# Splitting the MoE expert weight loads into smaller DMAs, with a bound on how many the sync engine keeps in flight

A Trainium2 kernel in raw Bass, reviewed for correctness before it was run.

## The reference

~~~python
import jax, jax.numpy as jnp
from jax import lax
import numpy as np
D_MODEL = 1024
BATCH = 1
SEQ = 512
DEPTH = 1
D_MIX = D_MODEL
M_HEADS = 4
M_HEAD_DIM = 128
D_MLSTM = M_HEADS * M_HEAD_DIM
D_GMLP = D_MIX - D_MLSTM
G_GROUPS = 4
G_DIM = D_GMLP // G_GROUPS
CHUNK = 128
CONV_K = 4
N_EXPERTS = 32
TOP_K = 4
D_FF = D_MODEL
SWIGLU_LIMIT = 7.0
SWIGLU_ALPHA = 1.702
MOE_BLOCK = 128
EPS = 1e-6
PROJ_SIZES = (D_MLSTM, D_MLSTM, D_MLSTM, D_MLSTM, M_HEADS, M_HEADS, D_GMLP, D_GMLP)
D_PROJ = sum(PROJ_SIZES)
kernel_name = "hybrid_mlstm_gmlp_moe"
def rms_norm(x, gain):
    xf = x.astype(jnp.float32)
    y = xf * lax.rsqrt(jnp.mean(xf * xf, axis=-1, keepdims=True) + EPS)
    return (y * gain).astype(x.dtype)
def layer_norm(x, gain):
    xf = x.astype(jnp.float32)
    mu = jnp.mean(xf, axis=-1, keepdims=True)
    xc = xf - mu
    y = xc * lax.rsqrt(jnp.mean(xc * xc, axis=-1, keepdims=True) + EPS)
    return (y * gain).astype(x.dtype)
def causal_dwconv(x, w):
    S = x.shape[1]
    xp = jnp.pad(x, ((0, 0), (CONV_K - 1, 0), (0, 0)))
    y = xp[:, 0:S] * w[0]
    for j in range(1, CONV_K):
        y = y + xp[:, j:j + S] * w[j]
    return y
def mlstm_chunkwise(q, k, v, i_pre, f_pre):
    B, S, H, DH = q.shape
    nc = S // CHUNK
    out_dtype = q.dtype
    def chunks(t):
        return t.astype(jnp.float32).reshape(B, nc, CHUNK, H, DH).transpose(0, 3, 1, 2, 4)
    q = chunks(q)
    k = chunks(k) * (DH ** -0.5)
    v = chunks(v)
    log_i = i_pre.astype(jnp.float32).reshape(B, nc, CHUNK, H).transpose(0, 3, 1, 2)
    log_f = jax.nn.log_sigmoid(f_pre.astype(jnp.float32)).reshape(B, nc, CHUNK, H).transpose(0, 3, 1, 2)
    b = jnp.cumsum(log_f, axis=-1)
    b_last = b[..., -1]
    g = b_last[..., None] - b + log_i
    m_loc = jnp.max(g, axis=-1)
    w_loc = jnp.exp(g - m_loc[..., None])
    C_loc = jnp.einsum('bhcs,bhcsv,bhcsk->bhcvk', w_loc, v, k)
    n_loc = jnp.einsum('bhcs,bhcsk->bhck', w_loc, k)
    def step(carry, inp):
        C, n, m = carry
        Cl, nl, ml, bl = inp
        m_new = jnp.maximum(bl + m, ml)
        a = jnp.exp(bl + m - m_new)
        c = jnp.exp(ml - m_new)
        C_new = a[..., None, None] * C + c[..., None, None] * Cl
        n_new = a[..., None] * n + c[..., None] * nl
        return (C_new, n_new, m_new), (C, n, m)
    init = (jnp.zeros((B, H, DH, DH), jnp.float32),
            jnp.zeros((B, H, DH), jnp.float32),
            jnp.zeros((B, H), jnp.float32))
    xs = (jnp.moveaxis(C_loc, 2, 0), jnp.moveaxis(n_loc, 2, 0),
          jnp.moveaxis(m_loc, 2, 0), jnp.moveaxis(b_last, 2, 0))
    _, (C_prev, n_prev, m_prev) = lax.scan(step, init, xs)
    C_prev = jnp.moveaxis(C_prev, 0, 2)
    n_prev = jnp.moveaxis(n_prev, 0, 2)
    m_prev = jnp.moveaxis(m_prev, 0, 2)
    causal = jnp.tril(jnp.ones((CHUNK, CHUNK), dtype=bool))
    D = jnp.where(causal, b[..., :, None] - b[..., None, :] + log_i[..., None, :], -jnp.inf)
    a_inter = b + m_prev[..., None]
    m = jnp.maximum(a_inter, jnp.max(D, axis=-1))
    W = jnp.exp(D - m[..., None]) * jnp.einsum('bhctd,bhcsd->bhcts', q, k)
    inter = jnp.exp(a_inter - m)
    num = (jnp.einsum('bhcts,bhcsv->bhctv', W, v)
           + inter[..., None] * jnp.einsum('bhcvk,bhctk->bhctv', C_prev, q))
    den = jnp.sum(W, axis=-1) + inter * jnp.einsum('bhck,bhctk->bhct', n_prev, q)
    h = num / jnp.maximum(jnp.abs(den), jnp.exp(-m))[..., None]
    return h.transpose(0, 2, 3, 1, 4).reshape(B, S, H, DH).astype(out_dtype)
def spatial_gating(u, vg, ln_gain, w_spatial, b_spatial, out_gain):
    B, S, _ = u.shape
    nc = S // CHUNK
    u = jax.nn.gelu(u)
    vg = layer_norm(jax.nn.gelu(vg), ln_gain)
    vc = vg.reshape(B, nc, CHUNK, G_GROUPS, G_DIM)
    causal = jnp.tril(jnp.ones((CHUNK, CHUNK), dtype=bool))
    w = jnp.where(causal[None], w_spatial, 0.0)
    mixed = jnp.einsum('gts,bcsgd->bctgd', w, vc) + b_spatial.T[:, :, None]
    return rms_norm(u * mixed.reshape(B, S, D_GMLP), out_gain)
def hybrid_mixer(xn, w_in, conv_qk, b_igate, b_fgate, mlstm_norm_gain,
                 gmlp_ln_gain, w_spatial, b_spatial, gmlp_out_gain, w_out):
    B, S, _ = xn.shape
    proj = xn @ w_in
    splits = np.cumsum(PROJ_SIZES)[:-1].tolist()
    q, k, v, o, ig, fg, u, vg = jnp.split(proj, splits, axis=-1)
    qk = jax.nn.silu(causal_dwconv(jnp.concatenate([q, k], axis=-1), conv_qk))
    q, k = jnp.split(qk, 2, axis=-1)
    heads = lambda t: t.reshape(B, S, M_HEADS, M_HEAD_DIM)
    h = mlstm_chunkwise(heads(q), heads(k), heads(v), ig + b_igate, fg + b_fgate)
    h = layer_norm(h, mlstm_norm_gain)
    h_m = jax.nn.sigmoid(o) * h.reshape(B, S, D_MLSTM)
    h_g = spatial_gating(u, vg, gmlp_ln_gain, w_spatial, b_spatial, gmlp_out_gain)
    return jnp.concatenate([h_m, h_g], axis=-1) @ w_out
def moe_ffn(x, w_router, b_router, w_up, b_up, w_down, b_down):
    T, D = x.shape
    logits = (x @ w_router + b_router).astype(jnp.float32)
    top_logit, top_idx = lax.top_k(logits, TOP_K)
    gate = jax.nn.softmax(top_logit, axis=-1).astype(x.dtype)
    A = T * TOP_K
    flat_e = top_idx.reshape(A)
    flat_tok = jnp.arange(A, dtype=jnp.int32) // TOP_K
    flat_g = gate.reshape(A)
    order = jnp.argsort(flat_e)
    se, stok, sg = flat_e[order], flat_tok[order], flat_g[order]
    counts = jnp.bincount(flat_e, length=N_EXPERTS)
    padded = (counts + MOE_BLOCK - 1) // MOE_BLOCK * MOE_BLOCK
    start = jnp.cumsum(counts) - counts
    pend = jnp.cumsum(padded)
    pstart = pend - padded
    dest = pstart[se] + (jnp.arange(A) - start[se])
    n_blocks = -(-A // MOE_BLOCK) + N_EXPERTS
    nbuf = n_blocks * MOE_BLOCK
    tok_buf = jnp.zeros((nbuf,), jnp.int32).at[dest].set(stok)
    g_buf = jnp.zeros((nbuf,), x.dtype).at[dest].set(sg)
    block_e = jnp.minimum(jnp.searchsorted(pend, jnp.arange(n_blocks) * MOE_BLOCK, side='right'),
                          N_EXPERTS - 1)
    def block_fn(args):
        toks, g, e = args
        xb = x[toks]
        hb = xb @ w_up[e] + b_up[e]
        h_glu, h_lin = jnp.split(hb, 2, axis=-1)
        h_glu = jnp.minimum(h_glu, SWIGLU_LIMIT)
        h_lin = jnp.clip(h_lin, -SWIGLU_LIMIT, SWIGLU_LIMIT)
        act = h_glu * jax.nn.sigmoid(SWIGLU_ALPHA * h_glu) * (h_lin + 1.0)
        return (act @ w_down[e] + b_down[e]) * g[:, None]
    yb = lax.map(block_fn, (tok_buf.reshape(n_blocks, MOE_BLOCK),
                            g_buf.reshape(n_blocks, MOE_BLOCK), block_e))
    return jax.ops.segment_sum(yb.reshape(nbuf, D), tok_buf, num_segments=T)
def setup_inputs(seed: int = 0) -> dict:
    key = jax.random.key(seed)
    ks = jax.random.split(key, 24)
    nrm = lambda k, shape, s: jax.random.normal(k, shape, jnp.float32) * s
    L = DEPTH
    return {
        "x": nrm(ks[0], (BATCH, SEQ, D_MODEL), 1.0),
        "norm1_gain": 1.0 + nrm(ks[1], (L, D_MODEL), 0.05),
        "w_in": nrm(ks[2], (L, D_MODEL, D_PROJ), D_MODEL ** -0.5),
        "conv_qk": nrm(ks[3], (L, CONV_K, 2 * D_MLSTM), CONV_K ** -0.5),
        "b_igate": nrm(ks[4], (L, M_HEADS), 0.1),
        "b_fgate": jnp.linspace(3.0, 6.0, M_HEADS, dtype=jnp.float32)[None] + nrm(ks[5], (L, M_HEADS), 0.1),
        "mlstm_norm_gain": 1.0 + nrm(ks[6], (L, M_HEADS, M_HEAD_DIM), 0.05),
        "gmlp_ln_gain": 1.0 + nrm(ks[7], (L, D_GMLP), 0.05),
        "w_spatial": nrm(ks[8], (L, G_GROUPS, CHUNK, CHUNK), CHUNK ** -0.5),
        "b_spatial": 1.0 + nrm(ks[9], (L, G_GROUPS, CHUNK), 0.1),
        "gmlp_out_gain": 1.0 + nrm(ks[10], (L, D_GMLP), 0.05),
        "w_out": nrm(ks[11], (L, D_MIX, D_MODEL), D_MIX ** -0.5),
        "norm2_gain": 1.0 + nrm(ks[12], (L, D_MODEL), 0.05),
        "w_router": nrm(ks[13], (L, D_MODEL, N_EXPERTS), D_MODEL ** -0.5),
        "b_router": nrm(ks[14], (L, N_EXPERTS), 0.01),
        "w_up": nrm(ks[15], (L, N_EXPERTS, D_MODEL, 2 * D_FF), D_MODEL ** -0.5),
        "b_up": nrm(ks[16], (L, N_EXPERTS, 2 * D_FF), 0.02),
        "w_down": nrm(ks[17], (L, N_EXPERTS, D_FF, D_MODEL), D_FF ** -0.5),
        "b_down": nrm(ks[18], (L, N_EXPERTS, D_MODEL), 0.02),
        "final_gain": 1.0 + nrm(ks[19], (D_MODEL,), 0.05),
    }
def reference(x, norm1_gain, w_in, conv_qk, b_igate, b_fgate, mlstm_norm_gain, gmlp_ln_gain,
              w_spatial, b_spatial, gmlp_out_gain, w_out, norm2_gain, w_router, b_router,
              w_up, b_up, w_down, b_down, final_gain):
    B, S, D = x.shape
    h = x
    for l in range(DEPTH):
        xn = rms_norm(h, norm1_gain[l])
        h = h + hybrid_mixer(xn, w_in[l], conv_qk[l], b_igate[l], b_fgate[l], mlstm_norm_gain[l],
                             gmlp_ln_gain[l], w_spatial[l], b_spatial[l], gmlp_out_gain[l], w_out[l])
        hn = rms_norm(h, norm2_gain[l])
        h = h + moe_ffn(hn.reshape(B * S, D), w_router[l], b_router[l], w_up[l], b_up[l],
                        w_down[l], b_down[l]).reshape(B, S, D)
    return rms_norm(h, final_gain)
_drawn_inputs = setup_inputs
def setup_inputs(seed=0):
    import zlib
    import numpy as np
    out = dict(_drawn_inputs(seed))
    spreads = {}
    factors = {'b_igate': 64.0, 'b_up': 6.246, 'b_down': 7.218}
    for name, (base, spread) in spreads.items():
        noise = np.random.default_rng([zlib.crc32(name.encode()), seed]).standard_normal(out[name].shape)
        drawn = base * np.exp(spread * noise) if base else spread * noise
        out[name] = __import__('jax').numpy.asarray(drawn.astype(out[name].dtype))
    for name, factor in factors.items():
        out[name] = (out[name] * factor).astype(out[name].dtype)
    return out
~~~

## The kernel before

This version passed the check below.

Parts that the change does not touch are left out, as marked.

~~~python
import concourse.bass as bass
from concourse import mybir
from contextlib import ExitStack
f32 = mybir.dt.float32
i32 = mybir.dt.int32
u32 = mybir.dt.uint32
ALU = mybir.AluOpType
ACT = mybir.ActivationFunctionType
AXX = mybir.AxisListType.X
P = 128
T = 512
D = 1024
NT = T // P
NK = D // P
H = 4
HD = 128
DH = H * HD
NE = 32
TOPK = 4
BT = 32
NBMAX = T * TOPK // BT + NE
NROW = (T + BT) * H
QC = D // H
LIMIT = 7.0
ALPHA = 1.702
EPS = 1e-6
BIG = 3.0e38
def hybrid_layer(nc, x, norm1_gain, w_in, conv_qk, b_igate, b_fgate, mlstm_norm_gain, gmlp_ln_gain,
                 w_spatial, b_spatial, gmlp_out_gain, w_out, norm2_gain, w_router, b_router,
                 w_up, b_up, w_down, b_down, final_gain, out):
    ctx = ExitStack()
    with ctx:
        def sb(name, shape, dt=f32):
            return ctx.enter_context(nc.sbuf_tensor(name, shape, dt))
        def sem(name):
            return ctx.enter_context(nc.semaphore(name))
        def sems(name, n):
            return [sem(f"{name}{i}") for i in range(n)]
        hres = nc.dram_tensor("hres", (NROW, QC), f32, kind="Internal").ap()
        hsrow = nc.dram_tensor("hsrow", (NROW, QC), f32, kind="Internal").ap()
        WSZ = 24576
        W = [sb("W0", [P, WSZ]), sb("W1", [P, WSZ])]
        UPH = NK * 2 * 512
        def up_half(par, h):
            return W[par][:, UPH * h:UPH * (h + 1)].rearrange("p (k g c) -> p k g c", k=NK, g=2)
        def down(par):
            return W[par][:, 2 * UPH:3 * UPH].rearrange("p (k n) -> p k n", k=NK)
        ident = sb("ident", [P, P])
# ... lines 49 to 80 left out
        R = W[1]
# ... lines 82 to 84 left out
        WT = R[:, 4096:6144].rearrange("p (c n) -> p c n", c=NT)
        kw = R[:, 6144:7680].rearrange("p (c n) -> p c n", c=3)
        logits = R[:, 7680:7808].rearrange("p (c n) -> p c n", c=NT)
        qkT = R[:, 8216:12312].rearrange("p (f t) -> p f t", f=8)
        osig = R[:, 12312:14360].rearrange("p (c n) -> p c n", c=NT)
        sigtmp = R[:, 12312:13336].rearrange("p (b n) -> p b n", b=2)
        ug = R[:, 14360:16408].rearrange("p (c n) -> p c n", c=NT)
        vg = R[:, 16408:18456].rearrange("p (c n) -> p c n", c=NT)
        G = R[:, 18456:24576]
        xin = G[:, 0:4096].rearrange("p (c n) -> p c n", c=NT)
        cm = [G[0:H, 768 * i:768 * (i + 1)].rearrange("p (c t) -> p c t", c=NT) for i in range(2)]
        Q = G[0:H, 1536:3584].rearrange("p (q c t) -> p q c t", q=4, c=NT)
        bT = G[0:H, 3584:4096].rearrange("p (c t) -> p c t", c=NT)
        mp = G[0:H, 4096:4101]
        Ml = G[0:H, 4104:4108]
        AT = G[:, 0:1024].rearrange("p (b n) -> p b n", b=2)
        ND = G[:, 1024:1540].rearrange("p (h d) -> p h d", h=H)
        Cst = G[:, 1540:2056].rearrange("p (h d) -> p h d", h=H)
        hnT = G[:, 2572:4620].rearrange("p (b k t) -> p b k t", b=2, k=NK)
        negM = G[0:H, 4620:5132].rearrange("p (c t) -> p c t", c=NT)
        wr = G[:, 5136:5392].rearrange("p (k n) -> p k n", k=NK)
        rb = G[:, 5392:5424]
        wg = G[:, 5424:5488].rearrange("p (k n) -> p k n", k=NK)
        sel = G[0:H, 5608:6120].rearrange("p (h t) -> p h t", h=H)
        grp = [W[0][:, 4096 * i:4096 * (i + 1)].rearrange("p (k n) -> p k n", k=NK) for i in range(6)]
        QG, KG, VG, VGG, UG, OG = 4, 5, 0, 1, 2, 3
        wo = W[0][:, 2 * UPH:3 * UPH].rearrange("p (k n) -> p k n", k=NK)
        S = W[0][:, UPH:2 * UPH]
        xres = S[:, 0:4096].rearrange("p (c n) -> p c n", c=NT)
        HT = S[:, 4096:6144].rearrange("p (b k t) -> p b k t", b=2, k=NK)
        HS = S[:, 6144:8192].rearrange("p (b n) -> p b n", b=2)
        vsqj = G[:, 2056:2568]
        sq1k = R[:, 16408:17432]
        wsp_src = ug[:, 0, :].rearrange("p (g s) -> p g s", g=H)
        rows_src = ug[0:60, 1, 0:P]
        st_f = W[0][:, 9216:9220]
        off[0] = 8216
        def r(n):
            off[0] += n
            return R[:, off[0] - n:off[0]]
        v8 = r(32).rearrange("p (c n) -> p c n", c=NT)
        i8 = r(32).bitcast(u32).rearrange("p (c n) -> p c n", c=NT)
        idxf = r(16).rearrange("p (c k) -> p c k", c=NT)
        gate = r(16).rearrange("p (c k) -> p c k", c=NT)
        gsum = r(4)
        grec = r(4)
        OH = r(512).rearrange("p (c k e) -> p c k e", c=NT, k=TOPK)
        OHD = r(512).rearrange("p (c k e) -> p c k e", c=NT, k=TOPK)
        Mk = r(128).rearrange("p (c e) -> p c e", c=NT)
        pos = r(128).rearrange("p (c e) -> p c e", c=NT)
        iota_i = r(96).bitcast(i32)
        iota_f = r(96)
        tokm_i = r(4).bitcast(i32)
        tokm = r(4)
        part_i = r(4).bitcast(i32)
        partf = r(4)
        ones = r(128)
        stri = r(128)
        tre = r(36)
        cnt = r(8)
        cnt_i = cnt.bitcast(i32)
        nbb = r(128)
        bbs = r(36)
        dest = r(16)
        lo, hi = r(16), r(16)
        Ue = r(2048).rearrange("p (a j t) -> p a j t", a=16, j=H)
        Gv = r(3072).rearrange("p (a w g) -> p a w g", a=16, w=2)
        rowf = r(96)
        zrow = r(256)
        B = [ctx.enter_context(nc.psum_tensor(f"B{i}", [P, 512], f32)) for i in range(8)]
        s_x = sems("s_x", NT)
        s_rows, s_wg, s_small, s_wsp, s_wr = sem("s_rows"), sem("s_wg"), sem("s_small"), sem("s_wsp"), sem("s_wr")
        s_grp = sems("s_grp", 6)
        s_wo, s_xres = sem("s_wo"), sem("s_xres")
        s_const = sem("s_const")
        s_xsq, s_xs, s_xT, s_xTe = sem("s_xsq"), sem("s_xs"), sem("s_xT"), sem("s_xTe")
        s_rT, s_rTe = sem("s_rT"), sem("s_rTe")
        s_gates, s_gneg, s_gln, s_lf = sem("s_gates"), sem("s_gneg"), sem("s_gln"), sem("s_lf")
        s_btok, s_rtok, s_rbT, s_q, s_tq, s_tqe = (sem("s_btok"), sem("s_rtok"), sem("s_rbT"), sem("s_q"),
                                                  sem("s_tq"), sem("s_tqe"))
        s_proj, s_pev = sem("s_proj"), sem("s_pev")
        s_conv, s_sig, s_qk = sem("s_conv"), sem("s_sig"), sem("s_qk")
        s_vnm, s_vsq, s_vh = sem("s_vnm"), sem("s_vsq"), sem("s_vh")
        s_wspT, s_wspe, s_wspm = sem("s_wspT"), sem("s_wspe"), sem("s_wspm")
        s_sp, s_hg, s_hsq, s_hgr = sem("s_sp"), sem("s_hg"), sem("s_hsq"), sem("s_hgr")
        s_nm, s_s, s_k = sem("s_nm"), sem("s_s"), sem("s_k")
        s_at, s_e, s_wt, s_kw = sem("s_at"), sem("s_e"), sem("s_wt"), sem("s_kw")
        s_p, s_nd = sem("s_p"), sem("s_nd")
        s_xc, s_lsq, s_hm = sem("s_xc"), sem("s_lsq"), sem("s_hm")
        s_hT, s_hTe, s_out, s_h, s_h2, s_hs = (sem("s_hT"), sem("s_hTe"), sem("s_out"), sem("s_h"), sem("s_h2"),
                                              sem("s_hs"))
        s_nT, s_nTe, s_lg, s_lge = sem("s_nT"), sem("s_nTe"), sem("s_lg"), sem("s_lge")
        s_rowst = sems("s_rowst", NT)
        s_trash = sem("s_trash")
        s_z = sem("s_z")
        s_rc, s_v8, s_ex = sem("s_rc"), sem("s_v8"), sem("s_ex")
        s_mk, s_cnt, s_nbb, s_bb, s_tab0, s_ug, s_tabs, s_tab = (sem("s_mk"), sem("s_cnt"), sem("s_nbb"), sem("s_bb"),
                                                                sem("s_tab0"), sem("s_ug"), sem("s_tabs"), sem("s_tab"))
        s_up = [sems(f"s_up{par}_", 2) for par in range(2)]
        s_dn = sems("s_dn", 2)
        s_bias = sems("s_bias", 2)
        s_eused, s_bused = sem("s_eused"), sem("s_bused")
        m_xg, m_xp, m_xT = sem("m_xg"), sem("m_xp"), sem("m_xT")
        m_u = sems("m_u", 2)
        m_z, m_gl, m_sg, m_lc, m_t, m_act = (sems(n, 2) for n in ("m_z", "m_gl", "m_sg", "m_lc", "m_t", "m_act"))
        m_A, m_aT = sems("m_A", 2), sems("m_aT", 2)
        m_y, m_yb, m_ys, m_sc, m_is, m_ig = sem("m_y"), sem("m_yb"), sem("m_ys"), sem("m_sc"), sem("m_is"), sem("m_ig")
        m_sd = sem("m_sd")
        f_in = sems("f_in", NT)
        f_gain, f_sq, f_out = sem("f_gain"), sem("f_sq"), sem("f_out")
        f_ready, f_y, f_r = sem("f_ready"), sem("f_y"), sem("f_r")
        s_xr, s_vr, s_hsr, s_lr, s_hr = sem("s_xr"), sem("s_vr"), sem("s_hsr"), sem("s_lr"), sem("s_hr")
        ch = {n: sem(f"chain_{n}") for n in ("dve", "pool", "act")}
        def chained(eng, name):
            n = [0]
            def link(ins):
                n[0] += 1
                ins.then_inc(ch[name], 1)
                eng.wait_ge(ch[name], n[0])
            return link
        def wcols(c0):
            return w_in[0, :, c0:c0 + 512].rearrange("(k p) n -> p k n", p=P)
        def load_up(eng, par, h, e):
            src = w_up[0, e].rearrange("e (k p) (g h c) -> (e p) g h k c", p=P, g=2, h=2)
            for g in range(2):
                eng.dma_start(up_half(par, h)[:, :, g, :], src[:, g, h]).then_inc(s_up[par][h], 16)
        def load_down(eng, par, e):
            eng.dma_start(down(par), w_down[0, e].rearrange("e (k p) n -> (e p) k n", p=P)).then_inc(s_dn[par], 16)
        def load_bias(eng, par, e):
            up = b_up[0, e].rearrange("e (a j c) -> (e j) a c", j=H, c=128)
            dn = b_down[0, e].rearrange("e (j c) -> (e j) c", j=H)
            for j in range(H):
                eng.dma_start(bias_up[par][BT * j:BT * (j + 1), :].rearrange("p (a c) -> p a c", c=128),
                              up[j:j + 1].broadcast_to([BT, 4, 128])).then_inc(s_bias[par], 16)
                eng.dma_start(bias_dn[par][BT * j:BT * (j + 1), :],
                              dn[j:j + 1].broadcast_to([BT, QC])).then_inc(s_bias[par], 16)
        NBIAS = 2 * H * 16
        block = ctx.enter_context(nc.Block())
        @block.sync
        def _(sp):
            for c in range(NT):
                sp.dma_start(xin[:, c, :], x[0, P * c:P * (c + 1), :]).then_inc(s_x[c], 16)
            for slot, c0 in ((QG, 0), (KG, 512), (VG, 1024), (VGG, 2568), (UG, 2056), (OG, 1536)):
                sp.dma_start(grp[slot], wcols(c0)).then_inc(s_grp[slot], 16)
            sp.wait_ge(s_proj, 8)
            sp.dma_start(wo, w_out[0].rearrange("(k p) n -> p k n", p=P)).then_inc(s_wo, 16)
            sp.wait_ge(s_proj, 16)
            load_up(sp, 0, 0, slice(0, 1))
            sp.wait_ge(s_proj, 24)
            for c in range(NT):
                sp.dma_start(xres[:, c, :], x[0, P * c:P * (c + 1), :]).then_inc(s_xres, 16)
            for c in range(NT):
                sp.wait_ge(s_hs, c + 1)
                rows = slice(P * H * c, P * H * (c + 1))
                sp.dma_start(hres[rows, :].rearrange("(p j) n -> p (j n)", j=H), xres[:, c, :]).then_inc(s_rowst[c], 16)
                sp.dma_start(hsrow[rows, :].rearrange("(p j) n -> p (j n)", j=H), HS[:, c % 2, :])\
                    .then_inc(s_rowst[c], 16)
            sp.wait_ge(s_out, 2 * NT)
            load_down(sp, 0, slice(0, 1))
            for c in range(NT):
                sp.wait_ge(s_rowst[c], 32)
            sp.wait_ge(s_lge, NT)
            load_up(sp, 0, 1, slice(0, 1))
            load_bias(sp, 0, slice(0, 1))
            load_bias(sp, 1, slice(1, 2))
            sp.wait_ge(s_tab, 1)
            sp.wait_ge(s_trash, 32)
            load_up(sp, 1, 0, slice(1, 2))
            load_up(sp, 1, 1, slice(1, 2))
            load_down(sp, 1, slice(1, 2))
            with sp.Fori(1, NE // 2) as i:
                for par in range(2):
                    sp.wait_ge(s_bused, 2 * i + (par - 1))
                    sp.wait_ge(s_eused, 2 * i + (par - 1))
                    e = bass.ts(2 * i + par, 1)
                    load_up(sp, par, 0, e)
                    load_up(sp, par, 1, e)
                    load_down(sp, par, e)
                    load_bias(sp, par, e)
            sp.wait_ge(s_eused, NE - 1)
            sp.dma_start(W[0][:, 4096:5120], final_gain.rearrange("(a n) -> a n", a=1).broadcast_to([P, D]))\
                .then_inc(f_gain, 16)
            sp.wait_ge(f_ready, 1)
            for c in range(NT):
                rows = slice(P * H * c, P * H * (c + 1))
                sp.dma_start(W[0][:, D * c:D * (c + 1)], hres[rows, :].rearrange("(p j) n -> p (j n)", j=H))\
                    .then_inc(f_in[c], 16)
            for c in range(NT):
                sp.wait_ge(f_y, c + 1)
                sp.dma_start(out[0, P * c:P * (c + 1), :], W[0][:, D * c:D * (c + 1)]).then_inc(f_out, 16)
            sp.wait_ge(f_out, 16 * NT)
        @block.gpsimd
        def _(pool):
            link = chained(pool, "pool")
            link(pool.memset(half[:], -0.5))
            link(pool.memset(ident[:], 0.0))
            pool.affine_select(out=ident[:], in_=ident[:], compare_op=ALU.not_equal, fill=1.0, base=0,
                               pattern=[[-1, P]], channel_multiplier=1).then_inc(s_const, 1)
            link(pool.memset(tri, 1.0))
            pool.affine_select(out=tri, in_=tri, compare_op=ALU.is_ge, fill=0.0, base=0,
                               pattern=[[1, P]], channel_multiplier=-1).then_inc(s_const, 1)
            link(pool.memset(maskneg, 0.0))
            pool.affine_select(out=maskneg, in_=maskneg, compare_op=ALU.is_ge, fill=-BIG, base=0,
                               pattern=[[1, P]], channel_multiplier=-1).then_inc(s_const, 1)
            link(pool.memset(sel, 0.0))
            pool.affine_select(out=sel, in_=sel, compare_op=ALU.not_equal, fill=1.0, base=0,
                               pattern=[[-1, H], [0, P]], channel_multiplier=1).then_inc(s_const, 1)
            def rstd(col, n, done):
                link(pool.tensor_scalar(col, col, 1.0 / n, EPS, ALU.mult, ALU.add))
                pool.tensor_tensor(col, col, half[:, 0:col.shape[1]], ALU.pow).then_inc(done, 1)
            for c in range(NT):
                pool.wait_ge(s_xsq, c + 1)
                rstd(st[:, c:c + 1], D, s_xr)
            pool.wait_ge(s_wspe, 1)
            pool.affine_select(out=wspT.rearrange("p (g t) -> p g t", g=H), in_=wspT.rearrange("p (g t) -> p g t", g=H),
                               compare_op=ALU.is_ge, fill=0.0, base=0,
                               pattern=[[0, H], [1, P]], channel_multiplier=-1).then_inc(s_wspm, 1)
            for c in range(NT):
                pool.wait_ge(s_vsq, c + 1)
                rstd(st[:, 16 + c:17 + c], DH, s_vr)
            for c in range(NT):
                pool.wait_ge(s_hsq, c + 1)
                rstd(st[:, 20 + c:21 + c], DH, s_hsr)
            for c in range(NT):
                pool.wait_ge(s_lsq, H * (c + 1))
                rstd(st[:, 24:28], HD, s_lr)
                if c >= 1:
                    pool.wait_ge(s_h2, c)
                    rstd(st[:, 39 + c:40 + c], D, s_hr)
            pool.wait_ge(s_p, NT * H)
            pool.wait_ge(s_hm, NT)
            pool.wait_ge(s_hgr, NT)
            pool.iota(iota_i, pattern=[[1, NBMAX]], base=0, channel_multiplier=0).then_inc(s_rc, 1)
            pool.iota(tokm_i, pattern=[[P, NT]], base=-T, channel_multiplier=1).then_inc(s_rc, 1)
            pool.iota(part_i[:, 0:1], pattern=[[0, 1]], base=0, channel_multiplier=1).then_inc(s_rc, 1)
            pool.memset(ones, 1.0).then_inc(s_rc, 1)
            pool.memset(zrow, 0.0).then_inc(s_rc, 1)
            link(pool.memset(stri, 1.0))
            pool.affine_select(out=stri, in_=stri, compare_op=ALU.is_gt, fill=0.0, base=0,
                               pattern=[[1, P]], channel_multiplier=-1).then_inc(s_rc, 1)
            link(pool.memset(tre, 1.0))
            pool.affine_select(out=tre, in_=tre, compare_op=ALU.is_gt, fill=0.0, base=0,
                               pattern=[[1, 36]], channel_multiplier=-1).then_inc(s_rc, 1)
            pool.wait_ge(s_h2, NT)
            rstd(st[:, 43:44], D, s_hr)
            pool.wait_ge(s_rc, 7)
            for buf in (hres, hsrow):
                pool.dma_start(buf[T * H:NROW, :], zrow).then_inc(s_trash, 16)
            for c in range(NT):
                pool.wait_ge(s_rowst[c], 32)
            pool.wait_ge(s_trash, 32)
            pool.wait_ge(s_tab, 1)
            total = pool.value_load(base_tab[0:1, NE:NE + 1], min_val=NE, max_val=NBMAX - 1)
            def gather(g):
                pool.tensor_copy(idx_g[:], idx_tab[:, bass.ts(g, 1)]).then_inc(m_ig, 1)
                pool.wait_ge(m_ig, g + 1)
                pool.nop(nofuse=True)
                pool.indirect_dma_start(out=xg, out_offset=None, in_=hsrow,
                                        in_offset=bass.IndirectOffsetOnAxis(ap=idx_g[:, 0:1], axis=0))\
                    .then_inc(m_xg, 16)
            def scatter(g):
                pool.tensor_copy(idx_s[:], idx_tab[:, bass.ts(g, 1)]).then_inc(m_is, 1)
                pool.wait_ge(m_is, g + 1)
                pool.wait_ge(m_ys, g + 1)
                pool.nop(nofuse=True)
                pool.indirect_dma_start(out=hres, out_offset=bass.IndirectOffsetOnAxis(ap=idx_s[:, 0:1], axis=0),
                                        in_=ysb, in_offset=None, compute_op=ALU.add).then_inc(m_sc, 16)
            gather(0)
            pool.wait_ge(m_xp, 1)
            gather(1)
            scatter(0)
            with pool.Fori(1, total) as g:
                pool.wait_ge(m_xp, g + 1)
                pool.nop(nofuse=True)
                gather(g + 1)
                pool.wait_ge(m_sc, 16 * g)
                pool.nop(nofuse=True)
                scatter(g)
            pool.wait_ge(m_sc, 16 * total)
            pool.nop(nofuse=True)
            pool.wait_ge(m_xg, 16 * total + 16)
            pool.nop(nofuse=True)
            pool.memset(idx_s[:], 0).then_inc(f_ready, 1)
            for c in range(NT):
                pool.wait_ge(f_sq, c + 1)
                rstd(st_f[:, c:c + 1], D, f_r)
        @block.scalar
        def _(act):
            link = chained(act, "act")
            rows = rows_src
            act.dma_start(rows[0:8, :], norm1_gain[0].rearrange("(k p) -> k p", p=P)).then_inc(s_rows, 16)
            act.dma_start(rows[8:12, :], mlstm_norm_gain[0]).then_inc(s_rows, 16)
            act.dma_start(rows[12:16, :], gmlp_out_gain[0].rearrange("(k p) -> k p", p=P)).then_inc(s_rows, 16)
            act.dma_start(rows[16:24, :], norm2_gain[0].rearrange("(k p) -> k p", p=P)).then_inc(s_rows, 16)
            act.dma_start(rows[24:56, :], conv_qk[0].rearrange("j (f p) -> (j f) p", p=P)).then_inc(s_rows, 16)
            act.dma_start(rows[56:60, :], b_spatial[0]).then_inc(s_rows, 16)
            act.dma_start(wg, w_in[0, :, 2048:2056].rearrange("(k p) n -> p k n", p=P)).then_inc(s_wg, 16)
            act.dma_start(bg[:, 0:4], b_igate.broadcast_to([P, H])).then_inc(s_small, 16)
# ... lines 383 to 428 left out
            def squares_gating(c):
                act.wait_ge(s_hg, c + 1)
                act.wait_ge(*((s_hsq, c) if c >= 1 else (s_vsq, NT)))
                act.activation(vsqj, hcat[:, c, DH:D], ACT.Square, accum_out=st[:, 20 + c:21 + c]).then_inc(s_hsq, 1)
            def exps(c):
# ... lines 434 to 440 left out
            def squares_heads(c):
                act.wait_ge(s_xc, c + 1)
                act.wait_ge(*((s_lsq, H * c) if c >= 1 else (s_hsq, NT)))
                for h in range(H):
                    act.activation(vsqj[:, HD * h:HD * (h + 1)], hcat[:, c, HD * h:HD * (h + 1)], ACT.Square,
# ... lines 446 to 476 left out
        def _(dve):
            link = chained(dve, "dve")
            V = nc.vector
# ... lines 480 to 505 left out
            def conv(f):
                dve.wait_ge(s_pev, f + 1)
                for j in range(4):
                    w = rowsT[:, 24 + 8 * j + f:25 + 8 * j + f]
                    if j == 0:
                        ins = V.tensor_scalar(qkT[:, f, :], qkpre[:, f, 0:T], w, None, ALU.mult)
                    else:
                        ins = V.scalar_tensor_tensor(qkT[:, f, :], qkpre[:, f, j:j + T], w, qkT[:, f, :],
                                                     ALU.mult, ALU.add)
# ... lines 515 to 517 left out
            def silu(f):
                dve.wait_ge(s_sig, f + 1)
                V.scalar_tensor_tensor(qkT[:, f, :], qkT[:, f, :], 1.0 if f < 4 else HD ** -0.5,
                                       sigtmp[:, f % 2, :], ALU.mult, ALU.mult).then_inc(s_qk, 1)
            def gates_rows():
# ... lines 523 to 590 left out
            def numerators(c):
                if c >= 1:
                    dve.wait_ge(s_hm, c)
                for h in range(H):
                    dve.wait_ge(s_p, H * c + h + 1)
                    b = B[3 + h % 2]
                    if c == 0:
                        V.tensor_copy(Cst[:, h, :], b[:, 258:387])
                        V.tensor_copy(ND[:, h, :], b[:, 0:129]).then_inc(s_nd, 1)
                    else:
                        if c < NT - 1:
                            V.scalar_tensor_tensor(Cst[:, h, :], Cst[:, h, :], tq[:, 2, c, h:h + 1], b[:, 258:387],
# ... lines 603 to 617 left out
            def heads_gate(c):
                dve.wait_ge(s_lr, c + 1)
                for h in range(H):
                    s = slice(HD * h, HD * (h + 1))
                    ins = V.scalar_tensor_tensor(hcat[:, c, s], hcat[:, c, s], st[:, 24 + h:25 + h], osig[:, c, s],
                                                 ALU.mult, ALU.mult)
# ... lines 624 to 630 left out
            def residual(c):
                for n in range(2):
                    dve.wait_ge(s_out, 2 * c + n + 1)
                    if c == 0 and n == 0:
                        dve.wait_ge(s_xres, 16 * NT)
                    s = slice(512 * n, 512 * (n + 1))
                    V.tensor_tensor(xres[:, c, s], B[5 + n][:], xres[:, c, s], ALU.add).then_inc(s_h, 1)
            def second_norm(c):
# ... lines 639 to 771 left out
        def _(pe):
# ... lines 773 to 823 left out
            for g in range(H):
                ins = nc.tensor.transpose(B[4][:, P * g:P * (g + 1)], wsp_src[:, g, :], ident[:])
            ins.then_inc(s_wspT, 1)
            for c in range(NT):
                tokens(12 + c, c, VGG)
            for c in range(NT):
                tokens(16 + c, c, UG)
            for c in range(NT):
                tokens(20 + c, c, OG)
            pe.wait_ge(s_wspm, 1)
            for c in range(NT):
                pe.wait_ge(s_vh, c + 1)
                if c >= 2:
                    pe.wait_ge(s_hg, c - 1)
                for g in range(H):
                    ins = mm(B[6 + c % 2][:, P * g:P * (g + 1)], wspT[:, P * g:P * (g + 1)], vg[:, c, P * g:P * (g + 1)],
                             start=True, stop=True)
                ins.then_inc(s_sp, 1)
            def chunk_products(c):
                t = slice(P * c, P * (c + 1))
                if c >= 1:
                    pe.wait_ge(s_at, c)
                for h in range(H):
                    ins = mm(B[0][:, P * h:P * (h + 1)], sel[:, h, :], negM[:, c, :], start=True, stop=True)
                ins.then_inc(s_nm, 1)
                if c >= 1:
                    pe.wait_ge(s_wt, c)
                for h in range(H):
                    ins = mm(B[1][:, P * h:P * (h + 1)], qkT[:, H + h, t], qkT[:, h, t], start=True, stop=True)
                ins.then_inc(s_s, 1)
                if c < NT - 1:
                    if c >= 1:
                        pe.wait_ge(s_kw, H * c)
                    for h in range(H):
                        ins = nc.tensor.transpose(B[2][:, P * h:P * (h + 1)], qkT[:, H + h, t], ident[:])
                    ins.then_inc(s_k, 1)
            def chunk_heads(c):
                pe.wait_ge(s_wt, c + 1)
                if c < NT - 1:
                    pe.wait_ge(s_kw, H * (c + 1))
                for h in range(H):
                    i = H * c + h
                    if i >= 2:
                        pe.wait_ge(s_nd, i - 1)
                    b = B[3 + h % 2]
                    ins = mm(b[:, 0:129], WT[:, c, P * h:P * (h + 1)], vaug[:, c, h, :], start=True, stop=True)
                    if c >= 1:
                        ins = mm(b[:, 129:258], qkT[:, h, P * c:P * (c + 1)], Cst[:, h, :], start=True, stop=True)
                    if c < NT - 1:
                        ins = mm(b[:, 258:387], kw[:, c, HD * h:HD * (h + 1)], vaug[:, c, h, :], start=True, stop=True)
                    ins.then_inc(s_p, 1)
            def transposes(src, done, c, hf, before):
                if before:
                    pe.wait_ge(*before)
                for k in range(4):
                    ins = nc.tensor.transpose(B[7][:, P * k:P * (k + 1)], src[:, P * (4 * hf + k):P * (4 * hf + k + 1)], ident[:])
                ins.then_inc(done, 1)
            pe.wait_ge(s_pev, 24)
            pe.wait_ge(s_qk, 8)
            chunk_products(0)
            for it in range(NT + 2):
                if it + 1 < NT:
                    chunk_products(it + 1)
                if it < NT:
                    chunk_heads(it)
                if 1 <= it <= NT:
                    c = it - 1
                    pe.wait_ge(s_hm, c + 1)
                    pe.wait_ge(s_hgr, c + 1)
                    transposes(hcat[:, c, :], s_hT, c, 0, (s_lge, c - 1) if c >= 2 else None)
                    transposes(hcat[:, c, :], s_hT, c, 1, (s_hTe, 2 * c + 1))
                    pe.wait_ge(s_hTe, 2 * c + 2)
                    pe.wait_ge(s_wo, 16)
                    for n in range(2):
                        if c >= 1:
                            pe.wait_ge(s_h, 2 * (c - 1) + n + 1)
                        for k in range(NK):
                            ins = mm(B[5 + n][:], HT[:, c % 2, k, :], wo[:, k, 512 * n:512 * (n + 1)],
                                     start=(k == 0), stop=(k == NK - 1))
                        ins.then_inc(s_out, 1)
                if it >= 2:
                    c = it - 2
                    pe.wait_ge(s_hs, c + 1)
                    transposes(HS[:, c % 2, :], s_nT, c, 0, (s_lge, c) if c == NT - 1 else None)
                    transposes(HS[:, c % 2, :], s_nT, c, 1, (s_nTe, 2 * c + 1))
                    pe.wait_ge(s_nTe, 2 * c + 2)
                    pe.wait_ge(s_wr, 16)
                    for k in range(NK):
                        ins = mm(B[7][:, 0:NE], hnT[:, c % 2, k, :], wr[:, k, :], start=(k == 0), stop=(k == NK - 1))
                    ins.then_inc(s_lg, 1)
            pe.wait_ge(s_mk, 1)
            pe.wait_ge(s_rc, 7)
            for c in range(NT):
                mm(B[0][0:NE, 0:1], Mk[:, c, :], ones[:, 0:1], start=(c == 0), stop=(c == NT - 1))
            for c in range(NT):
                for d in range(c + 1):
                    ins = mm(B[2][:, NE * c:NE * (c + 1)], stri if d == c else ones, Mk[:, d, :],
                             start=(d == 0), stop=(d == c))
            ins.then_inc(s_cnt, 1)
            pe.wait_ge(s_nbb, 1)
            mm(B[1][:, 0:NE + 1], nbb[0:NE, :], tre[0:NE, 0:NE + 1], start=True, stop=True).then_inc(s_bb, 1)
            pe.wait_ge(s_ug, 1)
            for a in range(NT * TOPK):
                ins = mm(B[3][:, 0:2 * NBMAX], Ue[:, a].rearrange("p j t -> p (j t)"),
                         Gv[:, a].rearrange("p w g -> p (w g)"), start=(a == 0), stop=(a == NT * TOPK - 1))
            ins.then_inc(s_tabs, 1)
            def transpose_block(g):
                pe.wait_ge(m_xg, 16 * g + 16)
                for h in range(2):
                    ins = nc.tensor.transpose(B[2][:, P * h:P * (h + 1)], xg[:, P * h:P * (h + 1)], ident[:])
                ins.then_inc(m_xp, 1)
            pe.wait_ge(s_tab, 1)
            transpose_block(0)
            with pe.Fori(0, NE // 2) as i:
                for par in range(2):
                    first = pe.value_load(base_tab[0:1, bass.ts(2 * i + par, 1)], min_val=0, max_val=NBMAX - 2)
                    last = pe.value_load(base_tab[0:1, bass.ts(2 * i + par + 1, 1)], min_val=1, max_val=NBMAX - 1)
                    with pe.Fori(first, last) as g:
                        pe.wait_ge(m_xT, g + 1)
                        for h in range(2):
                            pe.wait_ge(s_up[par][h], 32 * i + 32)
                            w = up_half(par, h)
                            for k in range(NK):
                                o = P * (k % 2) + BT * (k // 2)
                                for j in range(H):
                                    ins = mm(B[h][BT * j:BT * (j + 1), 0:256].rearrange("p (g c) -> p g c", g=2),
                                             xT[:, o:o + BT], w[:, k, :, P * j:P * (j + 1)],
                                             start=(k == 0), stop=(k == NK - 1))
                            ins.then_inc(m_u[h], 1)
                        transpose_block(g + 1)
                        pe.wait_ge(s_dn[par], 16 * i + 16)
                        for h in range(2):
                            pe.wait_ge(m_act[h], g + 1)
                            nc.tensor.transpose(B[3 + h][:, 0:P], z[h][:, 128:256], ident[:]).then_inc(m_A[h], 1)
                            pe.wait_ge(m_aT[h], g + 1)
                            for q in range(H):
                                for j in range(H):
                                    ins = mm(B[5][BT * j:BT * (j + 1), 0:QC], aT[h][:, BT * q:BT * (q + 1)],
                                             down(par)[:, H * h + q, QC * j:QC * (j + 1)],
                                             start=(h == 0 and q == 0), stop=(h == 1 and q == H - 1))
                        ins.then_inc(m_y, 1)
                    mm(B[6][0:BT, 0:2], ident[:, 0:BT], ident[:, 0:2], start=True, stop=True).then_inc(s_eused, 1)
_INS = ["x", "norm1_gain", "w_in", "conv_qk", "b_igate", "b_fgate", "mlstm_norm_gain", "gmlp_ln_gain",
        "w_spatial", "b_spatial", "gmlp_out_gain", "w_out", "norm2_gain", "w_router", "b_router",
        "w_up", "b_up", "w_down", "b_down", "final_gain"]
_OUTS = [((1, T, D), "float32")]
def kernel(**inputs):
    import numpy as _np
    import concourse.bacc as _bacc
    from concourse import mybir as _mybir
    from concourse.bass_utils import run_bass_kernel_spmd as _run
    nc = _bacc.Bacc("TRN2", target_bir_lowering=False, num_devices=1)
    arrays, args = {}, []
    for name in _INS:
        a = _np.ascontiguousarray(inputs[name])
        arrays[f"in_{name}_dram"] = a
        args.append(nc.dram_tensor(f"in_{name}_dram", a.shape, _mybir.dt.from_np(a.dtype), kind="ExternalInput").ap())
    for i, (shape, dtype) in enumerate(_OUTS):
        dt = _mybir.dt.from_np(_np.dtype(dtype))
        args.append(nc.dram_tensor(f"out_{i}_dram", shape, dt, kind="ExternalOutput").ap())
    hybrid_layer(nc, *args)
    r = _run(nc, [arrays], core_ids=[0])
    return r.results[0]["out_0_dram"]
~~~

## The change

Each expert's weights are three blocks: two halves of the up projection and the down projection. The change cuts each block into four DMAs of 1/2 MiB-class size, indexed by `part`, so that other traffic can interleave with the weight stream. Within each 12-part loop the sync engine is meant to keep at most `AHEAD = 3` of an expert's parts outstanding by waiting for part `n - AHEAD` before it issues part `n`. The tensor engine's waits are rescaled to 64 per block per expert, which is four DMAs of 16.

~~~diff
--- before.py
+++ after.py
@@ -203,14 +203,21 @@
                 eng.wait_ge(ch[name], n[0])
             return link
         def wcols(c0):
             return w_in[0, :, c0:c0 + 512].rearrange("(k p) n -> p k n", p=P)
-        def load_up(eng, par, h, e):
+        def load_up(eng, par, h, e, part):
+            g, ks = part // 2, slice(4 * (part % 2), 4 * (part % 2) + 4)
             src = w_up[0, e].rearrange("e (k p) (g h c) -> (e p) g h k c", p=P, g=2, h=2)
-            for g in range(2):
-                eng.dma_start(up_half(par, h)[:, :, g, :], src[:, g, h]).then_inc(s_up[par][h], 16)
-        def load_down(eng, par, e):
-            eng.dma_start(down(par), w_down[0, e].rearrange("e (k p) n -> (e p) k n", p=P)).then_inc(s_dn[par], 16)
+            eng.dma_start(up_half(par, h)[:, ks, g, :], src[:, g, h, ks]).then_inc(s_up[par][h], 16)
+        def load_down(eng, par, e, part):
+            ks = slice(2 * part, 2 * part + 2)
+            src = w_down[0, e].rearrange("e (k p) n -> (e p) k n", p=P)
+            eng.dma_start(down(par)[:, ks, :], src[:, ks]).then_inc(s_dn[par], 16)
+        NPART = 4
+        AHEAD = 3
+        def load_all(eng, par, h_or_down, e):
+            for part in range(NPART):
+                load_down(eng, par, e, part) if h_or_down == 2 else load_up(eng, par, h_or_down, e, part)
         def load_bias(eng, par, e):
             up = b_up[0, e].rearrange("e (a j c) -> (e j) a c", j=H, c=128)
             dn = b_down[0, e].rearrange("e (j c) -> (e j) c", j=H)
             for j in range(H):
@@ -228,9 +235,9 @@
                 sp.dma_start(grp[slot], wcols(c0)).then_inc(s_grp[slot], 16)
             sp.wait_ge(s_proj, 8)
             sp.dma_start(wo, w_out[0].rearrange("(k p) n -> p k n", p=P)).then_inc(s_wo, 16)
             sp.wait_ge(s_proj, 16)
-            load_up(sp, 0, 0, slice(0, 1))
+            load_all(sp, 0, 0, slice(0, 1))
             sp.wait_ge(s_proj, 24)
             for c in range(NT):
                 sp.dma_start(xres[:, c, :], x[0, P * c:P * (c + 1), :]).then_inc(s_xres, 16)
             for c in range(NT):
@@ -239,28 +246,35 @@
                 sp.dma_start(hres[rows, :].rearrange("(p j) n -> p (j n)", j=H), xres[:, c, :]).then_inc(s_rowst[c], 16)
                 sp.dma_start(hsrow[rows, :].rearrange("(p j) n -> p (j n)", j=H), HS[:, c % 2, :])\
                     .then_inc(s_rowst[c], 16)
             sp.wait_ge(s_out, 2 * NT)
-            load_down(sp, 0, slice(0, 1))
+            load_all(sp, 0, 2, slice(0, 1))
             for c in range(NT):
                 sp.wait_ge(s_rowst[c], 32)
             sp.wait_ge(s_lge, NT)
-            load_up(sp, 0, 1, slice(0, 1))
+            load_all(sp, 0, 1, slice(0, 1))
             load_bias(sp, 0, slice(0, 1))
             load_bias(sp, 1, slice(1, 2))
             sp.wait_ge(s_tab, 1)
             sp.wait_ge(s_trash, 32)
-            load_up(sp, 1, 0, slice(1, 2))
-            load_up(sp, 1, 1, slice(1, 2))
-            load_down(sp, 1, slice(1, 2))
+            thirds = [[s_up[par][0], s_up[par][1], s_dn[par]] for par in range(2)]
+            for n in range(3 * NPART):
+                third, part = divmod(n, NPART)
+                if n >= AHEAD:
+                    t, q = divmod(n - AHEAD, NPART)
+                    sp.wait_ge(thirds[1][t], 16 * (q + 1))
+                load_down(sp, 1, slice(1, 2), part) if third == 2 else load_up(sp, 1, third, slice(1, 2), part)
             with sp.Fori(1, NE // 2) as i:
                 for par in range(2):
                     sp.wait_ge(s_bused, 2 * i + (par - 1))
                     sp.wait_ge(s_eused, 2 * i + (par - 1))
                     e = bass.ts(2 * i + par, 1)
-                    load_up(sp, par, 0, e)
-                    load_up(sp, par, 1, e)
-                    load_down(sp, par, e)
+                    for n in range(3 * NPART):
+                        third, part = divmod(n, NPART)
+                        if n >= AHEAD:
+                            t, q = divmod(n - AHEAD, NPART)
+                            sp.wait_ge(thirds[par][t], 64 * i + 16 * (q + 1))
+                        load_down(sp, par, e, part) if third == 2 else load_up(sp, par, third, e, part)
                     load_bias(sp, par, e)
             sp.wait_ge(s_eused, NE - 1)
             sp.dma_start(W[0][:, 4096:5120], final_gain.rearrange("(a n) -> a n", a=1).broadcast_to([P, D]))\
                 .then_inc(f_gain, 16)
@@ -940,9 +954,9 @@
                     last = pe.value_load(base_tab[0:1, bass.ts(2 * i + par + 1, 1)], min_val=1, max_val=NBMAX - 1)
                     with pe.Fori(first, last) as g:
                         pe.wait_ge(m_xT, g + 1)
                         for h in range(2):
-                            pe.wait_ge(s_up[par][h], 32 * i + 32)
+                            pe.wait_ge(s_up[par][h], 64 * i + 64)
                             w = up_half(par, h)
                             for k in range(NK):
                                 o = P * (k % 2) + BT * (k // 2)
                                 for j in range(H):
@@ -950,9 +964,9 @@
                                              xT[:, o:o + BT], w[:, k, :, P * j:P * (j + 1)],
                                              start=(k == 0), stop=(k == NK - 1))
                             ins.then_inc(m_u[h], 1)
                         transpose_block(g + 1)
-                        pe.wait_ge(s_dn[par], 16 * i + 16)
+                        pe.wait_ge(s_dn[par], 64 * i + 64)
                         for h in range(2):
                             pe.wait_ge(m_act[h], g + 1)
                             nc.tensor.transpose(B[3 + h][:, 0:P], z[h][:, 128:256], ident[:]).then_inc(m_A[h], 1)
                             pe.wait_ge(m_aT[h], g + 1)
~~~

## The check

The check is the build for the chip, then a run in the instruction-level simulator with its race detector on. The run must end, and the outputs must be finite and agree with the reference within bounds. The ways it can end:

A. it passes
B. a data race: two accesses to the same memory (SBUF, PSUM or DRAM) that nothing orders, a PSUM bank conflict among them
C. a semaphore race: a wait that different increments can meet, or an increment or clear that is not ordered with a wait and can change what the wait sees
D. deadlock or hang: instructions wait on each other for ever, whether the build finds the cycle, the simulator stops, or the run times out
E. NaN or inf turns up in an output or on the way
F. wrong values: finite, but they differ from the reference by more than the check allows
G. a read of memory that was never written or still holds another tile's data, or an access out of bounds
H. the build refuses the kernel: no space, an operand or instruction that the hardware rules do not allow, or a check of the builder such as low-precision accumulation
I. the chip stops the program with an error

## The review, before the run

**Shapes and coverage.** `up_half(par, h)[:, ks, g, :]` is [128, 4, 512], and `src[:, g, h, ks]` is [128, 4, 512]. `part` 0..3 gives (g, ks) = (0, 0:4), (0, 4:8), (1, 0:4), (1, 4:8), so every k and g is written once. `down(par)[:, ks, :]` and `src[:, ks]` are both [128, 2, 1024], and four parts cover k = 0..7. Safe.

**Counts for the consumer.** Each block gets 4 × 16 = 64 per expert. Expert 0 goes through `load_all` (64 on each of `s_up[0][0]`, `s_up[0][1]`, `s_dn[0]`), and expert 1 through the unrolled loop (64 each). Loop trip i adds another 64, so the total through trip i is 64(i+1). `pe.wait_ge(s_up[par][h], 64 * i + 64)` and `pe.wait_ge(s_dn[par], 64 * i + 64)` therefore need every increment issued so far. The next expert of that parity is issued only after `s_eused`, so no later increment can stand in. These waits are unambiguous. The largest value is 1024, below the 1536 that `m_xg` may reach.

**Reuse of W.** Loads into a parity still follow `sp.wait_ge(s_bused, ...)` and `sp.wait_ge(s_eused, 2 * i + (par - 1))`. Expert 0's blocks are issued at the same points as before: after `s_proj` 16, after `s_out`, and after `s_rowst` and `s_lge`. The last overwrite of W[0] still follows `s_eused`. No new data hazard is visible.

**Deadlock.** The new SP waits depend only on DMAs that SP has already issued. Part n waits for a count that parts 0..n-3 can reach, so the waits can be satisfied. Bias loads are issued later but still follow `s_bused`.

**The throttle waits, least trusted.** In the preload of expert 1, parts 0, 1 and 2 are all issued with `.then_inc(s_up[1][0], 16)` and no wait between them. At n = 3, `divmod(0, 4)` gives t = 0, q = 0, so SP executes `sp.wait_ge(thirds[1][t], 16 * (q + 1))`, that is `s_up[1][0] >= 16`. Up to 48 can be pending on that semaphore.

The author means "part 0 has landed". Part 1, part 2, or a mixture of per-engine increments from all three can reach 16 equally well. The Trainium skill's DMA page says that a completion count is the sum of increments from up to 16 engines finishing independently. It adds that two in-flight DMAs sharing a semaphore make an intermediate wait meaningless, and that completion is not FIFO per issuing engine.

The same holds at n = 4: wait 32, with parts 1, 2 and 3 possibly pending, so the reachable total is 64. At n = 5 the wait is 48 with 64 reachable. It repeats in every trip through `64 * i + 16 * (q + 1)`. Only q = 3 waits for the full count.

No data depends on these waits: they only pace the issue, and PE waits for the total. Values would be right whichever DMA finished first. The wait itself is still one that different increments can meet, which a detector of semaphore races can report whatever the wait protects.

The old code avoids this pattern in the visible lines. It uses one semaphore per chunk (`s_x`, `s_grp`, `f_in`), and it waits for the full total where DMAs share one (`s_xres` 16 * NT, `s_trash` 32, `f_out` 16 * NT). One semaphore per in-flight slot, up to `AHEAD`, would repair it.

**Build.** Wait values affine in the loop register and dynamic expert slices were already in use. There are more dynamic DMAs per trip (40 against 26), which is a small register risk.

**Numerics.** Unchanged: same bytes, same matmul order.

A 19%, B 3%, C 71%, D 2%, E 0%, F 1%, G 1%, H 3%, I 0%.

Forecast: C

## The result

The version failed with a semaphore race.

~~~text
SemaphoreRace: SP (I-122) waits for semaphore $190 s_up1_0 >= 16, which can be met by SP (I-118) (incremented it to 16) and also by SP (I-120) (incremented it to 48): on hardware the wait may pass after either.
~~~

## The repair

A later version passed the same check. Against the failing version:

~~~diff
--- before.py
+++ after.py
@@ -174,20 +174,19 @@
         s_hT, s_hTe, s_out, s_h, s_h2, s_hs = (sem("s_hT"), sem("s_hTe"), sem("s_out"), sem("s_h"), sem("s_h2"),
                                               sem("s_hs"))
         s_nT, s_nTe, s_lg, s_lge = sem("s_nT"), sem("s_nTe"), sem("s_lg"), sem("s_lge")
         s_rowst = sems("s_rowst", NT)
         s_trash = sem("s_trash")
         s_z = sem("s_z")
         s_rc, s_v8, s_ex = sem("s_rc"), sem("s_v8"), sem("s_ex")
         s_mk, s_cnt, s_nbb, s_bb, s_tab0, s_ug, s_tabs, s_tab = (sem("s_mk"), sem("s_cnt"), sem("s_nbb"), sem("s_bb"),
                                                                 sem("s_tab0"), sem("s_ug"), sem("s_tabs"), sem("s_tab"))
-        s_up = [sems(f"s_up{par}_", 2) for par in range(2)]
-        s_dn = sems("s_dn", 2)
+        s_w = [[sems(f"s_w{par}_{third}_", 2) for third in range(3)] for par in range(2)]
         s_bias = sems("s_bias", 2)
         s_eused, s_bused = sem("s_eused"), sem("s_bused")
         m_xg, m_xp, m_xT = sem("m_xg"), sem("m_xp"), sem("m_xT")
         m_u = sems("m_u", 2)
         m_z, m_gl, m_sg, m_lc, m_t, m_act = (sems(n, 2) for n in ("m_z", "m_gl", "m_sg", "m_lc", "m_t", "m_act"))
         m_A, m_aT = sems("m_A", 2), sems("m_aT", 2)
         m_y, m_yb, m_ys, m_sc, m_is, m_ig = sem("m_y"), sem("m_yb"), sem("m_ys"), sem("m_sc"), sem("m_is"), sem("m_ig")
         m_sd = sem("m_sd")
         f_in = sems("f_in", NT)
@@ -199,27 +198,26 @@
             n = [0]
             def link(ins):
                 n[0] += 1
                 ins.then_inc(ch[name], 1)
                 eng.wait_ge(ch[name], n[0])
             return link
         def wcols(c0):
             return w_in[0, :, c0:c0 + 512].rearrange("(k p) n -> p k n", p=P)
         def load_up(eng, par, h, e, part):
-            g, ks = part // 2, slice(4 * (part % 2), 4 * (part % 2) + 4)
             src = w_up[0, e].rearrange("e (k p) (g h c) -> (e p) g h k c", p=P, g=2, h=2)
-            eng.dma_start(up_half(par, h)[:, ks, g, :], src[:, g, h, ks]).then_inc(s_up[par][h], 16)
+            eng.dma_start(up_half(par, h)[:, :, part, :], src[:, part, h]).then_inc(s_w[par][h][part], 16)
         def load_down(eng, par, e, part):
-            ks = slice(2 * part, 2 * part + 2)
+            ks = slice(4 * part, 4 * part + 4)
             src = w_down[0, e].rearrange("e (k p) n -> (e p) k n", p=P)
-            eng.dma_start(down(par)[:, ks, :], src[:, ks]).then_inc(s_dn[par], 16)
-        NPART = 4
-        AHEAD = 3
+            eng.dma_start(down(par)[:, ks, :], src[:, ks]).then_inc(s_w[par][2][part], 16)
+        NPART = 2
+        AHEAD = 2
         def load_all(eng, par, h_or_down, e):
             for part in range(NPART):
                 load_down(eng, par, e, part) if h_or_down == 2 else load_up(eng, par, h_or_down, e, part)
         def load_bias(eng, par, e):
             up = b_up[0, e].rearrange("e (a j c) -> (e j) a c", j=H, c=128)
             dn = b_down[0, e].rearrange("e (j c) -> (e j) c", j=H)
             for j in range(H):
                 eng.dma_start(bias_up[par][BT * j:BT * (j + 1), :].rearrange("p (a c) -> p a c", c=128),
                               up[j:j + 1].broadcast_to([BT, 4, 128])).then_inc(s_bias[par], 16)
@@ -250,35 +248,34 @@
             load_all(sp, 0, 2, slice(0, 1))
             for c in range(NT):
                 sp.wait_ge(s_rowst[c], 32)
             sp.wait_ge(s_lge, NT)
             load_all(sp, 0, 1, slice(0, 1))
             load_bias(sp, 0, slice(0, 1))
             load_bias(sp, 1, slice(1, 2))
             sp.wait_ge(s_tab, 1)
             sp.wait_ge(s_trash, 32)
-            thirds = [[s_up[par][0], s_up[par][1], s_dn[par]] for par in range(2)]
             for n in range(3 * NPART):
                 third, part = divmod(n, NPART)
                 if n >= AHEAD:
                     t, q = divmod(n - AHEAD, NPART)
-                    sp.wait_ge(thirds[1][t], 16 * (q + 1))
+                    sp.wait_ge(s_w[1][t][q], 16)
                 load_down(sp, 1, slice(1, 2), part) if third == 2 else load_up(sp, 1, third, slice(1, 2), part)
             with sp.Fori(1, NE // 2) as i:
                 for par in range(2):
                     sp.wait_ge(s_bused, 2 * i + (par - 1))
                     sp.wait_ge(s_eused, 2 * i + (par - 1))
                     e = bass.ts(2 * i + par, 1)
                     for n in range(3 * NPART):
                         third, part = divmod(n, NPART)
                         if n >= AHEAD:
                             t, q = divmod(n - AHEAD, NPART)
-                            sp.wait_ge(thirds[par][t], 64 * i + 16 * (q + 1))
+                            sp.wait_ge(s_w[par][t][q], 16 * i + 16)
                         load_down(sp, par, e, part) if third == 2 else load_up(sp, par, third, e, part)
                     load_bias(sp, par, e)
             sp.wait_ge(s_eused, NE - 1)
             sp.dma_start(W[0][:, 4096:5120], final_gain.rearrange("(a n) -> a n", a=1).broadcast_to([P, D]))\
                 .then_inc(f_gain, 16)
             sp.wait_ge(f_ready, 1)
             for c in range(NT):
                 rows = slice(P * H * c, P * H * (c + 1))
                 sp.dma_start(W[0][:, D * c:D * (c + 1)], hres[rows, :].rearrange("(p j) n -> p (j n)", j=H))\
@@ -946,32 +943,35 @@
                 for h in range(2):
                     ins = nc.tensor.transpose(B[2][:, P * h:P * (h + 1)], xg[:, P * h:P * (h + 1)], ident[:])
                 ins.then_inc(m_xp, 1)
             pe.wait_ge(s_tab, 1)
             transpose_block(0)
             with pe.Fori(0, NE // 2) as i:
                 for par in range(2):
                     first = pe.value_load(base_tab[0:1, bass.ts(2 * i + par, 1)], min_val=0, max_val=NBMAX - 2)
                     last = pe.value_load(base_tab[0:1, bass.ts(2 * i + par + 1, 1)], min_val=1, max_val=NBMAX - 1)
+                    for part in range(NPART):
+                        pe.wait_ge(s_w[par][0][part], 16 * i + 16)
+                        pe.wait_ge(s_w[par][1][part], 16 * i + 16)
                     with pe.Fori(first, last) as g:
                         pe.wait_ge(m_xT, g + 1)
                         for h in range(2):
-                            pe.wait_ge(s_up[par][h], 64 * i + 64)
                             w = up_half(par, h)
                             for k in range(NK):
                                 o = P * (k % 2) + BT * (k // 2)
                                 for j in range(H):
                                     ins = mm(B[h][BT * j:BT * (j + 1), 0:256].rearrange("p (g c) -> p g c", g=2),
                                              xT[:, o:o + BT], w[:, k, :, P * j:P * (j + 1)],
                                              start=(k == 0), stop=(k == NK - 1))
                             ins.then_inc(m_u[h], 1)
                         transpose_block(g + 1)
-                        pe.wait_ge(s_dn[par], 64 * i + 64)
+                        for part in range(NPART):
+                            pe.wait_ge(s_w[par][2][part], 16 * i + 16)
                         for h in range(2):
                             pe.wait_ge(m_act[h], g + 1)
                             nc.tensor.transpose(B[3 + h][:, 0:P], z[h][:, 128:256], ident[:]).then_inc(m_A[h], 1)
                             pe.wait_ge(m_aT[h], g + 1)
                             for q in range(H):
                                 for j in range(H):
                                     ins = mm(B[5][BT * j:BT * (j + 1), 0:QC], aT[h][:, BT * q:BT * (q + 1)],
                                              down(par)[:, H * h + q, QC * j:QC * (j + 1)],
                                              start=(h == 0 and q == 0), stop=(h == 1 and q == H - 1))
~~~

## Which parts matter

Each of these was run through the same check:

- the repair without its part at lines 955 to 955 (from `with pe.Fori(first, last) as g:`) of the failing version: failed with a data race ("RaceCondition: Single-core race (core 0) / READ(W0) without proper synchronization with prior op WRITE(W0) that updates s_w0_1_0 to 16, but this READ only waited on s_w0_1_0 >= 0. The prior op is SDMA packets on HWDGE queue of SP (qSPDynamicHW) engines 0,1,2,3,4,5,6,7,8,9,10,11,12,13,14,15 (#27 on engine 0). / Prior Instruction I-92 :  SP DMACopy wait:S[s_lge]>=4 out=[dt.float32@W0_set+8192:[[24576, 128], [1024, 8], [1, 512]]] in=[dt.float32@in_w_up_dram_set+512:[[2048, 128], [262144, 8], [1, 512]]] queue=qSPDynamicHW mode=Copy oob_is_err=True cce_op=Alu")

## Why

**The fault.** The change puts four DMAs on one semaphore and then waits for counts below the sum of those already issued. In the preload of expert 1, SP issues parts n = 0, 1 and 2, each through `.then_inc(s_up[par][h], 16)` with par = 1 and h = 0. Nothing waits between them, because `if n >= AHEAD:` is false until n = 3.

At n = 3, `divmod(n - AHEAD, NPART)` gives t = 0, q = 0. SP then runs `sp.wait_ge(thirds[1][t], 16 * (q + 1))`, which is `s_up[1][0] >= 16`. By then 48 increments have been issued. The wait is meant to say "part 0 has landed", but DMAs on one queue are not ordered in completion, so part 1, part 2 or a mixture can supply 16.

**The message.** It names that semaphore and threshold: "s_up1_0 >= 16". It gives I-118 as the increment to 16 and I-120 as the increment to 48. These fit the first and third of the three unordered DMAs.

The tool shows only this wait. By the same count, n = 4 waits for 32 and n = 5 for 48, each with 64 issued. Then n = 7, 8 and 9 repeat it on `s_up[1][1]`, and n = 11 on `s_dn[1]` (16, with 48 issued). Only n = 6 and n = 10 ask for everything issued. The loop waits, `64 * i + 16 * (q + 1)`, have the same form.

**What removes it.**
- `s_w` replaces `s_up` and `s_dn` with one semaphore per (parity, block, part).
- The issuing lines increment `s_w[par][h][part]` and `s_w[par][2][part]`.
- The SP waits become `s_w[1][t][q], 16` and `16 * i + 16`. Each semaphore gets one DMA per expert. The next DMA on it comes only after `s_eused`. The wait therefore asks for that DMA's full count, and no other DMA can supply it.

This is a cure: the wait now proves that the named part has landed.

**What must follow.** PE has to wait on the new semaphores. The run that leaves out the up-projection waits before `with pe.Fori(first, last) as g:` failed with a data race. A read of W0 had "only waited on s_w0_1_0 >= 0" after I-92, whose output offset 8192 and source offset 512 match half 1, part 0 of expert 0. That run shows that a read of the up weights is left unordered once the old wait is gone and these are left out. It does not show that they must stand outside the block loop, nor is it evidence about the semaphore race. The down-projection waits play the same role by the code, but no run drops them.

**What may be incidental.** `NPART` from 4 to 2 and `AHEAD` from 3 to 2 make parts of 2 MiB instead of 1 MiB and need 12 semaphores instead of 24. Four parts with a semaphore each should remove the ambiguity too (not run), if the semaphores fit. A core has 256, and the message gives `$190` to `s_up1_0`, the 91st of the 144 created in the printed code. If the numbers follow the order of creation, 12 are left, and four parts would need 18 more than the failing version, so the smaller `NPART` may have been needed.

**Not settled.** No run isolates the semaphore split, the part sizes or `AHEAD`. Keeping the shared semaphores and dropping only the throttle waits would also leave no partial wait (not run).

## On a chip

By the code, probably no wrong values: the ambiguous waits only pace SP's issue, and PE still waits for the full `64 * i + 64` before reading weights. The Trainium skill's DMA page says that DMAs in flight on one semaphore can fill each other's counts, so on a chip the wait could pass before the named part has landed and let more parts be outstanding than `AHEAD` intends. No chip run is shown.

## The review in hindsight

The review forecast C and named the wait that the tool reported. The deciding step was to run the preload with numbers: three parts issued with no wait between them, 48 pending, then `s_up[1][0] >= 16`. It also kept two questions apart, saying that "No data depends on these waits" while the wait "is still one that different increments can meet". That kept a harmless-looking throttle from being passed as safe.

Its proposed repair was "One semaphore per in-flight slot, up to `AHEAD`". The later version used one per part instead. The slot form was not run, and the review did not work out how PE's per-block waits would count across slots that several blocks share.

A slip outside the review: the intent gives the parts a "1/2 MiB-class size", but `[128, 4, 512]` and `[128, 2, 1024]` of float32 are 1 MiB each. It has no bearing on the fault.

## What to carry to other kernels

When one DMA is split into several on the same semaphore, list every wait on it and compare its threshold with the total that may have been issued before the wait passes; unless the later DMAs are issued only once the ones meant are known to have landed, for instance behind a wait for their full count, a threshold below that total can be met by DMAs other than the ones meant, or by a mixture of their increments. A wait that only limits how many transfers are in flight is checked like one that guards data. Give each of the DMAs that are in flight together and must be told apart its own semaphore, and move every consumer's wait with it: in the partial run, a consumer left without its waits became a data race.
